# A change to a kernel

A Trainium2 kernel in raw Bass. Each change is traced through the code before it is run; then its result is given, and at the end why.

## The inputs

From the reference program:

~~~python
D_MODEL = 1024
BATCH = 1
SEQ = 512
DEPTH = 1
C_CONV = 512
CONV_WIDTH = 31
RW_HEADS = 8
RW_HEAD_DIM = 64
RW_WIDTH = RW_HEADS * RW_HEAD_DIM
LORA_W = 32
LORA_A = 32
LORA_G = 96
N_BRANCH = 2
PK_HEADS = 8
PK_DIM = 256
PK_HALF = PK_DIM // 2
N_KEYS = 128
N_EXPERTS = N_KEYS * N_KEYS
PK_TOPK = 16
EXPERT_BLOCK = 128
NORM_EPS = 1e-6
LN_EPS = 1e-5
GN_EPS = 64e-5
COL_CONV = 2 * C_CONV
COL_RKV = 3 * RW_WIDTH
COL_LORA = LORA_W + LORA_A + LORA_G
COL_GATE = N_BRANCH * D_MODEL
D_IN = COL_CONV + COL_RKV + COL_LORA + COL_GATE
kernel_name = 'hybrid_conv_rwkv7_peer_block'
_drawn_inputs = setup_inputs
def setup_inputs(seed: int = 0) -> dict:
    key = jax.random.key(seed)
    ks = jax.random.split(key, 40)
    f32 = jnp.float32
    L = DEPTH
    def nrm(k, shape, std):
        return jax.random.normal(k, shape, f32) * std
    def ones_noise(k, shape, base=1.0):
        return base + 0.05 * jax.random.normal(k, shape, f32)
    return {
        'x': jax.random.normal(ks[0], (BATCH, SEQ, D_MODEL), f32),
        'norm_mix_g': ones_noise(ks[1], (L, D_MODEL)),
        'w_in': nrm(ks[2], (L, D_MODEL, D_IN), D_MODEL ** -0.5),
        'conv_dw': nrm(ks[3], (L, CONV_WIDTH, C_CONV), CONV_WIDTH ** -0.5),
        'conv_dw_b': nrm(ks[4], (L, C_CONV), 0.02),
        'conv_ln_g': ones_noise(ks[5], (L, C_CONV)),
        'conv_ln_b': nrm(ks[6], (L, C_CONV), 0.02),
        'conv_pw': nrm(ks[7], (L, C_CONV, D_MODEL), C_CONV ** -0.5),
        'conv_pw_b': nrm(ks[8], (L, D_MODEL), 0.02),
        'rw_mu': jax.random.uniform(ks[9], (L, COL_RKV + COL_LORA), f32),
        'rw_w0': jax.random.uniform(ks[10], (L, RW_WIDTH), f32, -5.0, -1.0),
        'rw_w2': nrm(ks[11], (L, LORA_W, RW_WIDTH), 0.3 * LORA_W ** -0.5),
        'rw_a0': nrm(ks[12], (L, RW_WIDTH), 0.1),
        'rw_a2': nrm(ks[13], (L, LORA_A, RW_WIDTH), LORA_A ** -0.5),
        'rw_g2': nrm(ks[14], (L, LORA_G, RW_WIDTH), LORA_G ** -0.5),
        'rw_k_k': ones_noise(ks[15], (L, RW_WIDTH), 0.85),
        'rw_k_a': ones_noise(ks[16], (L, RW_WIDTH)),
        'rw_r_k': nrm(ks[17], (L, RW_HEADS, RW_HEAD_DIM), 0.1),
        'rw_gn_g': ones_noise(ks[18], (L, RW_WIDTH)),
        'rw_gn_b': nrm(ks[19], (L, RW_WIDTH), 0.02),
        'rw_w_o': nrm(ks[20], (L, RW_WIDTH, D_MODEL), RW_WIDTH ** -0.5),
        'w_out': nrm(ks[21], (L, D_MODEL, D_MODEL), D_MODEL ** -0.5),
        'norm_ffn_g': ones_noise(ks[22], (L, D_MODEL)),
        'peer_wq': nrm(ks[23], (L, D_MODEL, PK_HEADS * PK_DIM), D_MODEL ** -0.5),
        'peer_keys': nrm(ks[24], (L, PK_HEADS, 2, N_KEYS, PK_HALF), PK_HALF ** -0.5),
        'peer_u': nrm(ks[25], (L, N_EXPERTS, D_MODEL), D_MODEL ** -0.5),
        'peer_v': nrm(ks[26], (L, N_EXPERTS, D_MODEL), 0.25),
        'norm_f_g': ones_noise(ks[27], (D_MODEL,)),
    }
def setup_inputs(seed=0):
    import zlib
    import numpy as np
    out = dict(_drawn_inputs(seed))
    spreads = {}
    factors = {'conv_dw_b': 3.136,
     'conv_ln_b': 4.842,
     'conv_pw_b': 3.677,
     'rw_w2': 5.589,
     'rw_a0': 3.529,
     'rw_k_k': 12.095,
     'rw_gn_g': 3.119,
     'rw_gn_b': 15.329,
     'conv_ln_g': 3.101,
     'norm_ffn_g': 3.207}
    for name, (base, spread) in spreads.items():
        noise = np.random.default_rng([zlib.crc32(name.encode()), seed]).standard_normal(out[name].shape)
        drawn = base * np.exp(spread * noise) if base else spread * noise
        out[name] = __import__('jax').numpy.asarray(drawn.astype(out[name].dtype))
    for name, factor in factors.items():
        out[name] = (out[name] * factor).astype(out[name].dtype)
    return out
~~~

## The kernel

This version passes the check below. Parts that the changes do not touch are left out, as marked.

~~~python
from contextlib import ExitStack
import numpy as np
import concourse.bass as bass
from concourse import mybir
F32 = mybir.dt.float32
F32R = mybir.dt.float32r
U32 = mybir.dt.uint32
U16 = mybir.dt.uint16
ALU = mybir.AluOpType
ACT = mybir.ActivationFunctionType
AX = mybir.AxisListType
P = 128
D, T = 1024, 512
DC = D // P
CB = 512 // P
TAPS = 31
HEADS, HD = 8, 64
CHUNK = 64
TT = T // P
LW, LA, LG = 32, 32, 96
# ... lines 21 to 25 left out
C_ID, C_M1024, C_M512, C_HEAD1, C_CENTER, C_IOTA = range(6)
NCONST = 6
# ... lines 28 to 57 left out
SM, SX = 8, 2
# ... lines 59 to 63 left out
def build(nc, xT, xR, consts, smalls, sels, reset, vecs, wlora, wall, w2a2, g2, keysT, uT, u_tab, v_tab, gfrow,
          folds, w_dram, g_dram, gate_dram, y):
    def at(name, kb, shape, dt=F32):
        return nc.alloc_sbuf_tensor_at(name, shape, dt, offset=16512 + int(kb * KB))
    cst = at("cst", 0, [P, NCONST, P])
# ... lines 69 to 91 left out
    xin = at("xin", 159, [P, DC, T])
# ... lines 93 to 95 left out
    wL = at("wL", 149, [P, WSPL, DC, P], F32R)
    wlo = at("wlo", 125, [P, DC, LW + LA + LG])
    wloH = at("wloH", 130.25, [P, DC, LW + LA + LG], F32R)
# ... lines 99 to 105 stand in the diff
    ld = at("ld", 12, [P, CB, P])
    cum = at("cum", 14, [P, CB, P])
    em = at("em", 16, [P, CB, P])
# ... lines 109 to 116 left out
    be = at("be", 131, [P, CB, P])
# ... lines 118 to 152 left out
    sq2 = at("sq2", 66, [P, 2, T])
    rs2 = at("rs2", 70, [P, T])
# ... lines 155 to 196 left out
    ring = [at(f"ring{k}", o, [P, D]) for k, o in enumerate(RING)]
# ... lines 198 to 203 left out
    gfb = at("gfb", 36, [P, D])
    yo = at("yo", 12, [P, TT, D])
    sqj = at("sqj", 28, [P, D])
    def C(i):
        return cst[:, i, :]
# ... lines 209 to 225 left out
    def half(q):
        return slice(HD * q, HD * q + HD)
    def strip(q):
        return slice(XN * q, XN * q + XN)
    def tile(t):
        return slice(t * P, (t + 1) * P)
    def dense(t):
        return slice(t * P, min((t + 1) * P, TN))
# ... lines 234 to 254 left out
    with ExitStack() as ctx:
        def sem(name):
            return ctx.enter_context(nc.semaphore(name))
        units = [ctx.enter_context(nc.psum_tensor(f"unit{i}", [P, 2, 512], F32)) for i in range(4)]
        bank = [units[i // 2][:, i % 2, :] for i in range(8)]
        filled = [sem(f"bank{i}_filled") for i in range(8)]
# ... lines 261 to 268 stand in the diff
        w_loaded = [sem(f"w{i}_loaded") for i in range(WRAW)]
        wh_ready, wl_ready = sem("wh_ready"), sem("wl_ready")
# ... lines 271 to 277 stand in the diff
            "lerp_part", "lora_part", "lora_ready"])
        kk_squared, kk_root, knorm_ready = sem("kk_squared"), sem("kk_root"), sem("knorm_ready")
        cum_ready, exps_ready, affine_ready, rr_ready = (sem(n) for n in [
# ... lines 281 to 288 left out
        gate_loaded = [sem(f"gate{i}_loaded") for i in range(2)]
# ... lines 290 to 297 left out
        u_loaded = [sem(f"u{i}_loaded") for i in range(G)]
        v_loaded = [sem(f"v{i}_loaded") for i in range(G)]
        wg_loaded = [sem(f"wg{i}_loaded") for i in range(2)]
# ... lines 301 to 307 left out
        row_loaded = [sem(f"row{k}_loaded") for k in range(SR)]
# ... lines 309 to 314 left out
        def parts(t):
            return [slice(0, 512), slice(512, D)] if t == DT - 1 else [slice(0, D)]
# ... lines 317 to 332 left out
        def _(pe):
# ... lines 334 to 355 left out
            def mm(out, lhsT, rhs, start=True, stop=True):
                return pe.matmul(out, lhsT, rhs, start=start, stop=stop, skip_group_check=True)
            def mm3(out, lH, lL, rH, rL, first, last):
                mm(out, lH, rH, first, False)
                mm(out, lH, rL, False, False)
                return mm(out, lL, rH, False, last)
            def high_then_low(o, n, xH, xL, k0, k1, parts=None):
                for k in range(k0, k1):
# ... lines 364 to 371 left out
                    x = xL if k < 2 * DC and k % 2 else xH
                    last = mm(o[:, :], w[:, n % WSPL, c, :], x[:, c, :], k == 0, k == 3 * DC - 1)
                return last
# ... lines 375 to 383 stand in the diff
                last = high_then_low(o, n, hH, hL, k0, k1)
                if k1 == 3 * DC:
                    last.then_inc(fill_sem(f"w{n}"), 1)
# ... lines 387 to 391 left out
                first_half(n)
                second_half(n)
            def idle(count, n):
# ... lines 395 to 426 stand in the diff
                    if small:
                        small.pop(0)()
                assert not small
            def key_norms(n, k0, k1):
                u = begin_unit("knorm")
                pe.wait_ge(kk_squared, CB)
                def one(t, i):
                    last = mm(u[:, 0, t * HEADS:(t + 1) * HEADS], sqk[:, i, tile(t)], sel[:, i, :],
# ... lines 435 to 438 left out
            def to_channels(o, col):
                for i in range(CB):
                    for q in range(2):
                        hd = q * CB + i
                        last = mm(o[half(q), i * P:(i + 1) * P], col[:, hd:hd + 1].broadcast_to([P, HD]), C(C_ID))
                return last
            def low_rank(t):
                u = begin_unit(f"zw{t}", f"za{t}")
                for i in range(CB):
                    cols = slice(i * P, (i + 1) * P)
                    last_w = mm(u[:, 0, cols], w2a2_s[0:LW, cols], lwa[0:LW, tile(t)])
                    last_a = mm(u[:, 1, cols], w2a2_s[LW:LW + LA, cols], lwa[LW:LW + LA, tile(t)])
# ... lines 451 to 456 left out
            def products(t, which):
# ... lines 458 to 462 left out
                for k, (name, l, r) in enumerate(names):
                    for i in range(CB):
                        cols = slice(256 * k + HD * i, 256 * k + HD * i + HD)
                        for q, p in ((0, 0), (1, 1), (0, 1), (1, 0)):
                            last = mm(u[half(p), q, cols], f[l][half(q), i, half(p)], f[r][half(q), i, half(p)])
                    last.then_inc(fill_sem(f"{name}{t}"), 1)
                if which == 2:
                    for k in range(2):
                        last = mm(u[:, k, 256:512], C(C_HEAD1), pk[:, 2 * k:2 * k + 2, :])
                    last.then_inc(fill_sem(f"rk{t}"), 1)
            def token_major(t):
                pe.wait_ge(feats_ready, t + 1)
                for parts in ((("nktT", nkt), ("vT", v_in[:, :, tile(t)])), (("beT", be), ("keT", ke))):
                    u = begin_unit(*[f"{name}{t}" for name, _ in parts])
                    for k, (name, src) in enumerate(parts):
                        for i in range(CB):
                            last = pe.transpose(u[:, k, i * P:(i + 1) * P], src[:, i, :], C(C_ID))
                        last.then_inc(fill_sem(f"{name}{t}"), 1)
            def by_head(o, l, r, n=HD):
                for hd in range(HEADS):
                    for p in range(2):
                        last = mm(o[half(p), hd * n:(hd + 1) * n], l[half(p), hd, :], r[half(p), hd, :])
# ... lines 485 to 491 left out
            def blocks_of(u, k, hp, to, l, l_at, r, r_at):
                i, o, s = to[hp]
                assert l_at[hp][1] == r_at[hp][1] == i
                cols = slice(256 * k + HD * (s % 4), 256 * k + HD * (s % 4) + HD)
                return mm(u[half(o), s // 4, cols], l[half(i), l_at[hp][2], :], r[half(i), r_at[hp][2], :])
# ... lines 497 to 609 left out
            def centre(t):
                u = begin_unit(f"gc{t}")
                wait_taken(pe, f"SR{t}")
                mm(u[:, 0, :], C(C_CENTER), yt[:, :, tile(t)]).then_inc(fill_sem(f"gc{t}"), 1)
# ... lines 614 to 647 left out
            for n in range(W_CONV):
                if n == 5:
                    units_free()
                    pe.wait_ge(s_small, 32)
# ... lines 652 to 756 left out
            for d in range(DC):
                n = W_P + d
                pe.wait_ge(wh_ready, n + 1)
                for name, b, c0, xH, xL, ready, per in ((f"pw{d}", 2 * (d % 2), 0, cyH, cyL, cy_ready, 1),
                                                        (f"wo{d}", 2 * (d % 2) + 1, CB, oH, oL, o_ready, 0)):
                    o = begin(name, b)
                    for c in range(CB):
                        if d == 0:
                            pe.wait_ge(ready, c + 1 if per else TT)
                        mm(o[:, :], wH[:, n % WSPL, c0 + c, :], xH[:, c, :], c == 0, False)
                        mm(o[:, :], wH[:, n % WSPL, c0 + c, :], xL[:, c, :], False, False)
                    pe.wait_ge(wl_ready, n + 1)
                    for c in range(CB):
                        last = mm(o[:, :], wL[:, n % WSPL, c0 + c, :], xH[:, c, :], False, c == CB - 1)
# ... lines 771 to 773 left out
            def key_scores(m):
                o = begin(f"sc{m}", 1 + m % 2)
                wait_taken(pe, f"q{m}")
                pe.wait_ge(s_keys, 16)
                for t in range(TT):
                    last = mm(o[:, t * P:(t + 1) * P], qt[:, m % 2, t * P:(t + 1) * P], keys[:, m, :])
                last.then_inc(fill_sem(f"sc{m}"), 1)
            for m in range(2 * PKH):
                project(f"q{m}", 3 + m % 2, W_Q + m, xgH, xgL, None if m else xg_split)
# ... lines 783 to 789 stand in the diff
                last = mm(o[:, t:t + 1], rs2[:, tile(t)], C(C_ID)[:, 0:1], t == 0, t == TT - 1)
            last.then_inc(fill_sem("rt"), 1)
            pe.wait_ge(h_new, 2 * DC)
            for k in range(2):
                o = begin(f"hx{k}", 5 - k)
                for c in range(DC // 2):
                    for q in range(XS):
                        last = mm(o[strip(q), c * P:(c + 1) * P], h2f[:, 4 * k + c, TN:TD], C(C_ID))
                last.then_inc(fill_sem(f"hx{k}"), 1)
            for k in range(2):
                o = begin(f"ht{k}", 6 + k)
                for c in range(DC // 2):
                    last = pe.transpose(o[:, c * P:(c + 1) * P], h2f[:, 4 * k + c, TD:], C(C_ID))
                last.then_inc(fill_sem(f"ht{k}"), 1)
            for k in range(2):
                o = begin(f"xs{k}", 3 * k)
                for c in range(DC // 2):
                    last = pe.transpose(o[:, c * P:(c + 1) * P], x1[:, DT, 4 * k + c, :], C(C_ID))
                last.then_inc(fill_sem(f"xs{k}"), 1)
            def scores(n, s, quarter=None):
                for k in range(3 * DC) if quarter is None else range(6 * quarter, 6 * quarter + 6):
# ... lines 811 to 818 left out
                    last = mm(bank[4 + s][:, 0:TN], u[:, s, c, :], x[:, c, 0:TN], k == 0, k == 3 * DC - 1)
# ... lines 820 to 829 left out
            def across(name, b, src):
                o = begin(name, b)
                for t in range(DT):
                    last = pe.transpose(o[:, tile(t)], src(t), C(C_ID))
# ... lines 834 to 846 left out
            def begin_sum(t):
                for c in range(DC):
                    last = pe.matmul(acc[t][:, c // 4, (c % 4) * P:(c % 4 + 1) * P], x1[:, t, c, :], C(C_ID),
# ... lines 850 to 855 left out
            def beside_w(i, j):
                for b in range(4):
# ... lines 858 to 862 left out
                    for k in range(4):
                        last = mm(o[:, k * P:(k + 1) * P], oh2[:, b, k, :], rh[:, b, k, :])
# ... lines 865 to 874 left out
            def unit(q, g, final=False):
                pe.wait_ge(al_ready, G * q + g + 3)
                wait_low(pe, q, g)
                for t in range(DT):
                    toks = dense(t)
                    for l, r in ((aH, vH), (aH, vL), (aL, vH)):
                        for k in range(2):
                            last = mm(acc[t][0:toks.stop - toks.start, k, :], l[:, g, toks],
                                      r[:, g, k * 512:(k + 1) * 512], False, final)
                    if final and t == DT - 1:
                        pe.wait_ge(row_used, P // SM * 2 * SR)
                        for k in range(2):
                            last = mm(acc[t][P - XN:, k, :], fold[:, :], accX[:, 4 * k:4 * k + 4, :], False, True)
# ... lines 888 to 902 left out
            group(NG - 1, False)
        @block.sync
        def _(sp):
# ... lines 906 to 916 stand in the diff
            for s in range(2, WRAW):
                sp.dma_start(wraw[:, s, :, :], wall[s]).then_inc(w_loaded[s], 16)
            sp.dma_start(w2a2_s[:, :], w2a2).then_inc(s_small, 16)
            sp.dma_start(g2_s[:, :], g2).then_inc(s_small, 16)
# ... lines 921 to 958 left out
            rest = slice(P - XN, P)
# ... lines 960 to 1020 left out
            outs = [(t, cols) for t in (DT, *range(DT)) for cols in parts(t)]
            for n, (t, cols) in enumerate(outs):
                sp.wait_ge(y_ready, n + 1)
                sp.dma_start(y[t, :, cols], yo[:, t, cols]).then_inc(y_stored, 16)
            sp.wait_ge(y_stored, 16 * len(outs))
        @block.scalar
        def _(act):
            def fn(out, in_, f, **kw):
                return act.activation(out, in_, f, **kw)
# ... lines 1030 to 1037 left out
            def split_h(n):
                if n >= NW:
                    return
                act.wait_ge(w_loaded[n % WRAW], 16 * (n // WRAW + 1))
                if n >= WSPL:
                    wait_filled(act, wjob(n - WSPL))
# ... lines 1044 to 1063 stand in the diff
            wait_taken(act, "lora_a")
            fn(lwa[0:LW, :], lwa[0:LW, :], ACT.Tanh).then_inc(lora_ready, 1)
            wait_taken(act, "lora_b")
            fn(lgs[:, :], lgs[:, :], ACT.Sigmoid).then_inc(lora_ready, 1)
            def decay_and_a(t):
# ... lines 1069 to 1076 left out
                for i in range(CB):
                    fn(kn[:, i, :], k_in[:, i, tile(t)], ACT.Copy, scale=vc("kk", i))
# ... lines 1079 to 1082 left out
            def r_scaled(t):
                if t:
                    wait_filled(act, f"rk{t - 1}")
                for i in range(CB):
                    last = fn(pk[:, i, :], r_in[:, i, tile(t)], ACT.Copy, scale=vc("rk", i))
# ... lines 1088 to 1093 left out
            for n in range(W_CONV):
                wait_filled(act, f"w{n}")
                dst = {"k": k_in, "r": r_in, "v": v_in}[KRV[n // CB]]
                fn(dst[:, n % CB, :], ps(f"w{n}")[:, :], ACT.Copy, scale=omu[:, n:n + 1]).then_inc(lerp_part, 1)
                split_h(n + 2)
                if n == 3:
                    for i in range(CB):
                        wait_taken(act, f"w{i}")
                        fn(sqk[:, i, :], k_in[:, i, :], ACT.Square, scale=vc("kk", i)).then_inc(kk_squared, 1)
# ... lines 1103 to 1112 left out
            def after_fill(n):
# ... lines 1114 to 1123 left out
                split_h(n + 2)
            def token_copies(t):
                s = t % 2
                for k, (name, dst) in enumerate((("nktT", nm[s][:, :, 0:HD]), ("vT", v_tok[s][:, :, :]),
                                                 ("beT", bm[s][:, :, 0:HD]), ("keT", ke_tok[s][:, :, :]))):
                    wait_filled(act, f"{name}{t}")
                    fn(heads(dst), pu(f"{name}{t}")[:, k % 2, :].rearrange("p (c q n) -> p q c n", q=2, n=HD),
                       ACT.Copy).then_inc(take_sem(f"{name}{t}"), 1)
            def value_copies(a, b):
                for k, t in enumerate((a, b)):
                    wait_filled(act, f"MV{t}")
                    fn(nm[t % 2][:, :, HD:], pu(f"MV{t}")[:, k, :].rearrange("p (c n) -> p c n", n=HD),
                       ACT.Copy).then_inc(take_sem(f"MV{t}"), 1)
            def inverse_copies(lv, a, b):
                for i, t in enumerate((a, b)):
                    for k, (name, dst) in enumerate((("N", nn), ("NT", nt))):
# ... lines 1140 to 1142 left out
                        cols = 256 * (i if lv in (0, 4) else k)
                        fn(dst[t % 2][:, :, :].rearrange("p (q c) n -> p q (c n)", q=2),
                           pu(f"{name}{lv}_{t}")[:, :, cols:cols + 256], ACT.Copy).then_inc(
                               take_sem(f"{name}{lv}_{t}"), 1)
            def solved_copy(t):
                wait_filled(act, f"WS{t}")
                fn(ws[t % 2][:, :, :].rearrange("p a b -> p (a b)"), pu(f"WS{t}")[:, :, :].rearrange("p a b -> p (a b)"),
                   ACT.Copy).then_inc(take_sem(f"WS{t}"), 1)
            def input_copies(t):
                wait_filled(act, f"Y{t}")
                fn(bst[t % 2][:, :, :, :].rearrange("p a b c -> p a (b c)"), pu(f"B{t}")[:, :, 0:256],
                   ACT.Copy).then_inc(take_sem(f"B{t}"), 1)
                wait_taken(act, f"rk{t}")
                fn(by_chunk(yt, t), pu(f"Y{t}")[:, :, 256:].rearrange("p q (c n) -> p q c n", n=CHUNK),
                   ACT.Copy).then_inc(take_sem(f"Y{t}"), 1)
# ... lines 1158 to 1162 left out
            def centred(t):
# ... lines 1164 to 1167 left out
                fn(gsq[:, :, :], src, ACT.Square).then_inc(ysq_ready, 1)
                fn(yt[:, :, tile(t)], src, ACT.Copy).then_inc(take_sem(f"gc{t}"), 1)
# ... lines 1170 to 1173 left out
            def o_split(t):
                wait_taken(act, f"gg{t}")
                fn(oH[:, :, tile(t)], yt[:, :, tile(t)], ACT.Copy).then_inc(o_high, 1)
# ... lines 1177 to 1238 left out
            for i in range(CB):
                wait_taken(act, "cmean")
                fn(csq[:, i, :], cy[:, i, :], ACT.Square).then_inc(cy_sq, 1)
# ... lines 1242 to 1258 left out
            for i in range(CB):
                act.wait_ge(cy_swish, i + 1)
                fn(cyH[:, i, :], cy[:, i, :], ACT.Copy).then_inc(cy_high, 1)
# ... lines 1262 to 1264 left out
            for d in range(DC):
                wait_filled(act, f"wo{d}")
                split_h(W_P + d + 2)
                act.wait_ge(mixed, d + 1)
                fn(mixH[:, d, :], mm_[:, d % 2, :], ACT.Copy).then_inc(mix_high, 1)
            for d in range(DC):
                wait_filled(act, f"wout{d}")
                split_h(W_OUT + d + 2)
# ... lines 1273 to 1279 stand in the diff
                if m >= 2:
                    wait_filled(act, f"sc{m - 2}")
                fn(qt[:, m % 2, :], ps(f"q{m}")[:, :], ACT.Copy).then_inc(take_sem(f"q{m}"), 1)
                split_h(W_Q + m + 2)
                if m == 0:
                    wait_filled(act, "ms2")
                    root(rs2[:, :], "ms2", 0).then_inc(take_sem("ms2"), 1)
                elif 2 <= m < DC + 2:
                    act.wait_ge(h_new, DC + m - 1)
                    fn(h2H[:, m - 2, 0:TN], h2f[:, m - 2, 0:TN], ACT.Copy).then_inc(h_high, 1)
                if m == 2 * PKH - 2:
                    act.wait_ge(wl_ready, NW)
                    act.wait_ge(u_loaded[0], 16)
                    fn(uH[:, 0, :, :], uraw[:, 0, :, :], ACT.Copy).then_inc(uh_ready, 1)
            wait_filled(act, "rt")
            fn(rtok[:, :], ps("rt")[:, 0:TT], ACT.Copy).then_inc(take_sem("rt"), 1)
            for k in range(2):
                wait_filled(act, f"hx{k}")
                fn(h2X[:, 4 * k:4 * k + 4, :], ps(f"hx{k}").rearrange("p (c n) -> p c n", n=P), ACT.Copy).then_inc(
                    take_sem(f"hx{k}"), 1)
            wait_filled(act, "ht1")
            for name, dst in (("ht", h2T), ("xs", accs)):
                for k in range(2):
                    wait_filled(act, f"{name}{k}")
                    fn(dst[:, k * 512:(k + 1) * 512], ps(f"{name}{k}")[:, :], ACT.Copy).then_inc(
                        take_sem(f"{name}{k}"), 1)
            def u_high(n, lap, slot):
# ... lines 1307 to 1309 left out
                fn(uH[:, slot % 2, :, :], uraw[:, slot, :, :], ACT.Copy).then_inc(uh_ready, 1)
# ... lines 1311 to 1331 left out
            def across_copy(j, name):
                wait_filled(act, name)
                fn(et[:, j, :], ps(name)[:, 0:TD], ACT.Copy).then_inc(take_sem(name), 1)
# ... lines 1335 to 1353 left out
            def w_batches(i, j):
                for b in range(4):
                    act.wait_ge(wmm_done, 4 + 16 * i + 4 * j + b + 1)
                    o = 4 * (4 * (j % 2) + b)
                    fn(wst[:, 1 - j // 2, :, o:o + 4].rearrange("p e t -> p t e"),
                       bank[6 + b % 2][:, :].rearrange("p (t e) -> p t e", t=4), ACT.Copy).then_inc(wst_ready, 1)
# ... lines 1360 to 1372 left out
            def a_high(q, g):
                act.wait_ge(act_ready, G * q + g + 1 + G)
                act.wait_ge(unit_done, G * q + g + 1)
                fn(aH[:, g, :], af[:, g % 2, :], ACT.Copy).then_inc(ah_ready, 1)
            def v_high(q, g):
                act.wait_ge(v_loaded[g], 16 * q + 16)
                act.wait_ge(unit_done, G * q + g + 1)
                fn(vH[:, g, :], vraw[:, g, :], ACT.Copy).then_inc(vh_ready, 1)
# ... lines 1381 to 1410 left out
            def square_sum(n, t, src):
                if n:
                    act.wait_ge(squared, n)
                fn(sqj[:, :], src, ACT.Square, accum_out=ssq[:, t:t + 1]).then_inc(squared, 1)
                act.wait_ge(squared, n + 1)
                fn(rsf[:, t:t + 1], ssq[:, t:t + 1], ACT.Sqrt, bias=vc("eps", 0), scale=1.0 / D).then_inc(rooted, 1)
# ... lines 1417 to 1422 left out
        def _(dve):
# ... lines 1424 to 1431 left out
            def split_l(n):
                if n >= NW:
                    return
                dve.wait_ge(wh_ready, n + 1)
                if n == 2:
# ... lines 1437 to 1457 stand in the diff
            wait_taken(dve, "ms1")
            dve.reciprocal(root4[:, :], root4[:, :]).then_inc(inverse4, 1)
            dve.wait_ge(rs_spread, 1)
            for c in range(DC + 1):
                if c < DC:
                    stt(h[:, c, :], xin[:, c, :], vc("gmix", c), bank[3][:, :], ALU.mult, ALU.mult).then_inc(h_new, 1)
                if c:
                    dve.wait_ge(h_high, c)
# ... lines 1466 to 1472 stand in the diff
            lerp("lora_a", lwa[0:LW + LA, :], LW + LA, vc("mua", 0, 1, LW + LA), lora_part, 1, take_sem("lora_a"))
            lerp("lora_b", lgs[0:LG, :], LG, vc("mub", 0, 1, LG), lora_part, 2, take_sem("lora_b"))
            def features_a(t):
# ... lines 1476 to 1478 left out
                tick(dve.tensor_tensor_scan(flat(cum[:, :, :]), rst[:, :], flat(ld[:, :, :]), 0.0, ALU.mult, ALU.add))
                after()
                tt(ld[:, :, :], cum[:, :, :], ld[:, :, :], ALU.subtract).then_inc(cum_ready, 1)
# ... lines 1482 to 1557 left out
            def part(name, k):
                return pu(name)[:, :, 256 * k:256 * k + 256].rearrange("p q (c n) -> p q c n", n=HD)
            def masks(t, which):
                s = t % 2
                if which == 0:
                    wait_filled(dve, f"MT{t}")
                    tt(heads(nn[s][:, :, :]), part(f"M{t}", 0), small(S_E1), ALU.mult).then_inc(take_sem(f"M{t}"), 1)
                    tt(heads(lt[s][:, :, :]), part(f"MT{t}", 1), small(S_STRICT), ALU.mult).then_inc(
# ... lines 1566 to 1573 left out
                elif which == 2:
                    wait_filled(dve, f"rb{t}")
                    for k, (name, dst, m) in enumerate((("ak", mak[s][:, :, :], S_STRICT),
                                                        ("rb", bm[s][:, :, HD:], S_INCL))):
                        tt(heads(dst), part(f"{name}{t}", k), small(m), ALU.mult).then_inc(take_sem(f"{name}{t}"), 1)
                else:
                    wait_filled(dve, f"rk{t}")
                    tt(heads(mrk[s][:, :, :]), part(f"rq{t}", 0), small(S_INCL), ALU.mult).then_inc(
# ... lines 1582 to 1597 left out
            def transfers(t, mark):
# ... lines 1599 to 1601 left out
                tt(trans[t % 2][:, :, :, :], src[:, :, :, 0:HD], trans[t % 2][:, :, :, :], ALU.add).then_inc(
                    take_sem(f"at{t}"), 1)
                tt(by_chunk(r_in, t), src[:, :, :, HD:], by_chunk(r_in, t), ALU.add).then_inc(take_sem(f"rt{t}"), 1)
            def chained(c):
# ... lines 1606 to 1610 left out
                tt(flat(state[(c + 1) % 4][:, :, :]), pu(f"CH{c}")[:, 0, 0:256], flat(bst[t % 2][:, p, :, :]),
                   ALU.add).then_inc(take_sem(f"CH{c}"), 1)
            def state_added(t):
# ... lines 1614 to 1620 left out
                tt(dst, src, dst, ALU.add).then_inc(take_sem(f"SR{t}"), 1)
# ... lines 1622 to 1638 left out
            def o_low(t):
                dve.wait_ge(o_high, t + 1)
                tt(oL[:, :, tile(t)], yt[:, :, tile(t)], oH[:, :, tile(t)], ALU.subtract).then_inc(o_ready, 1)
# ... lines 1642 to 1732 left out
            for i in range(CB):
                last = tt(cy[:, i, :], cy[:, i, :], pu("cmean")[:, 0, :], ALU.subtract)
# ... lines 1735 to 1758 left out
            for i in range(CB):
                dve.wait_ge(cy_high, i + 1)
                tt(cyL[:, i, :], cy[:, i, :], cyH[:, i, :], ALU.subtract).then_inc(cy_ready, 1)
# ... lines 1762 to 1764 left out
            def mix_low(d):
                dve.wait_ge(mix_high, d + 1)
                tt(mixL[:, d, :], mm_[:, d % 2, :], mixH[:, d, :], ALU.subtract).then_inc(mix_ready, 1)
            for d in range(DC):
# ... lines 1769 to 1772 left out
                stt(ma[:, :], ps(f"pw{d}")[:, :], vc("pwb", d), sga[:, d % 2, :], ALU.add, ALU.mult).then_inc(
# ... lines 1774 to 1780 left out
                tt(mm_[:, d % 2, :], ma[:, :], mb[:, :], ALU.add).then_inc(mixed, 1)
                split_l(W_P + d + 2)
                mix_low(d)
            for d in range(DC):
                dve.wait_ge(xr_loaded, 16)
                wait_filled(dve, f"wout{d}")
                tt(x1[:, :, d, :], by_tile(ps(f"wout{d}")), x1[:, :, d, :], ALU.add).then_inc(take_sem(f"wout{d}"), 1)
                if d < DC - 1:
                    split_l(W_OUT + d + 2)
                dve.wait_ge(xg_high, d + 1)
                stt(by_tile(xgL[:, d, :]), x1[:, :, d, :], vc("gffn", d), by_tile(xgH[:, d, :]), ALU.mult,
                    ALU.subtract).then_inc(xg_split, 1)
# ... lines 1793 to 1800 stand in the diff
            for m in range(2 * PKH):
                if m < DC:
                    stt(by_tile(h2f[:, m, :]), x1[:, :, m, :], vc("gffn", m), by_tile(rs2[:, :]), ALU.mult, ALU.mult).then_inc(h_new, 1)
# ... lines 1804 to 1826 left out
            def gates_below_best():
                tick(dve.tensor_copy(gsum[:, :, :], best[:, :, :, 0]))
                after()
                tt(rows, rows, bc(flat_sum, TOPK), ALU.subtract).then_inc(best_sub, 1)
            def gates_divided():
                dve.wait_ge(best_exp, 1)
                tick(dve.tensor_reduce(flat_sum, rows, AX.X, ALU.add))
# ... lines 1834 to 1841 left out
            tick(dve.tensor_copy(iow[:, :, :], bc(C(C_IOTA)[:, 0:TOPK], PKH)))
            for t in range(TT):
                tick(tt(cand[:, :, 0:NTOP].rearrange("p h (a b) -> p h a b", b=TOPK),
                        bc2(tv[:, t, 0, :, 0:TOP_I], TOPK), bc1(tv[:, t, 1], TOP_I), ALU.add))
                tick(tt(cand[:, :, NTOP:].rearrange("p h (a b) -> p h a b", b=LOW_J),
                        bc2(tv[:, t, 0, :, TOP_I:], LOW_J), bc1(tv[:, t, 1, :, 0:LOW_J], TOPK - TOP_I), ALU.add))
# ... lines 1848 to 1866 left out
                tick(stt(c1[:, 0, :], cpart[:, 1, :], float(-skipped), cpart[:, 0, :], ALU.add, ALU.max))
                after()
                tick(stt(cdown[:, 0, :], c1[:, 0, :], float(-TOPK), cflat, ALU.mult, ALU.add))
# ... lines 1870 to 1899 left out
            for t, dst in ((DT, idx), (DT - 1, idxt)):
                stt(dst[:, :], ee[:, t, 0, :], float(NK), ee[:, t, 1, :], ALU.mult, ALU.add).then_inc(idx_ready, 1)
            def u_low(n, slot):
                dve.wait_ge(uh_ready, n + 1)
                tt(uL[:, slot % 2, :, :], uraw[:, slot, :, :], uH[:, slot % 2, :, :], ALU.subtract).then_inc(
# ... lines 1905 to 1937 left out
            def a_low(q, g):
                dve.wait_ge(ah_ready, G * q + g + 1)
                tt(aL[:, g, :], af[:, g % 2, :], aH[:, g, :], ALU.subtract).then_inc(al_ready, 1)
            def v_low(q, g):
# ... lines 1942 to 1944 left out
                tt(vL[:, g, :], vraw[:, g, :], vH[:, g, :], ALU.subtract).then_inc(vl_dve, 1)
# ... lines 1946 to 1956 left out
            def add_row(i, k):
# ... lines 1958 to 1961 left out
                row, total = (ring[k][:, :], accs[:, :]) if k < SM else (by_chunk_of_d(ring[k]), accX)
                stt(total, row, spa[:, k:k + 1], total, ALU.mult, ALU.add).then_inc(row_used, 1)
# ... lines 1964 to 2017 left out
            for n, t in enumerate((DT, *range(DT))):
# ... lines 2019 to 2022 left out
                for cols in parts(t):
                    stt(yo[:, t, cols], src[:, cols], rsf[:, t:t + 1], gfb[:, cols], ALU.mult, ALU.mult).then_inc(
                        y_ready, 1)
        @block.gpsimd
        def _(pool):
# ... lines 2028 to 2031 left out
            def load_gates(d):
# ... lines 2033 to 2035 left out
                else:
                    wait_taken(pool, f"pw{d - 2}")
# ... lines 2038 to 2045 stand in the diff
                    wait_filled(pool, "CH5")
                    load_gates(0)
# ... lines 2048 to 2055 left out
            pool.dma_start(keys[:, :, :], keysT).then_inc(s_keys, 16)
            for m in range(2 * PKH - 2):
# ... lines 2058 to 2060 left out
                pool.tensor_tensor(wL[:, n % WSPL, :, :], wraw[:, n % WRAW, :, :], wH[:, n % WSPL, :, :],
                                   ALU.subtract).then_inc(wl_ready, 1)
                if 2 <= m < DC + 2:
                    pool.wait_ge(h_high, DC + m - 1)
                    pool.tensor_tensor(h2L[:, m - 2, 0:TN], h2f[:, m - 2, 0:TN], h2H[:, m - 2, 0:TN],
                                       ALU.subtract).then_inc(h_split, 1)
            def u_low(n, slot):
                pool.wait_ge(uh_ready, n + 1)
                pool.tensor_tensor(uL[:, slot % 2, :, :], uraw[:, slot, :, :], uH[:, slot % 2, :, :],
                                   ALU.subtract).then_inc(ul_ready, 1)
# ... lines 2071 to 2086 left out
            def hots(i, steps=4):
# ... lines 2088 to 2090 left out
                for j in range(steps):
                    for b in range(4):
                        pool.wait_ge(wmm_done, 16 * i + 4 * j + b + 1)
                        pool.sem_inc(batch_begun, 1)
                        for k in range(POOL_HOT):
                            tok = 16 * j + 4 * b + k
                            ins = pool.tensor_scalar(oh2[:, b, k, :], C(C_IOTA), e2s[:, tok:tok + 1], None,
# ... lines 2098 to 2106 left out
            def v_low(q, g):
                pool.wait_ge(vh_ready, G * q + g + 1)
                pool.tensor_tensor(vL[:, g, :], vraw[:, g, :], vH[:, g, :], ALU.subtract).then_inc(vl_pool, 1)
# ... lines 2110 to 2151 left out
def kernel(x, norm_mix_g, w_in, conv_dw, conv_dw_b, conv_ln_g, conv_ln_b, conv_pw, conv_pw_b,
# ... lines 2153 to 2178 left out
    cols = {"gmix": columns(norm_mix_g[0]), "dw": dw, "dwb": columns(conv_dw_b[0]), "lng": columns(conv_ln_g[0]),
# ... lines 2180 to 2184 left out
    consts, smalls, sels, reset = constants()
# ... lines 2186 to 2216 left out
~~~

## The check

Each version is built for the chip and then run in the instruction-level simulator with its race detector on. The run must end, and the outputs must be finite and agree with the reference within bounds. A version can fail by a data race, a semaphore race, a deadlock, NaN or inf, wrong values, a read of memory that it has not written, or a refusal by the build. The simulator fills memory that was never written with NaN and refuses most reads of bytes that still belong to an earlier tile.

## Change 1, to the kernel above

~~~diff
--- before.py
+++ after.py
@@ -99,7 +99,7 @@
     wloL = at("wloL", 135.5, [P, DC, LW + LA + LG], F32R)
     sq = at("sq", 191, [P, DC, T])
     root4 = at("root4", 80.90625, [P, TT])
-    rs = at("rs", 179, [P, T])
+    per_d = at("per_d", 80.9375, [P, 1])
     sqk = at("sqk", 181, [P, CB, T])
     gst = at("gst", 135, [P, 2, T])
     sgb = at("sgb", 139, [P, T])
@@ -261,8 +261,8 @@
         taken = [sem(f"bank{i}_taken") for i in range(8)]
         turn = {}
         fills, takes = [0] * 8, [0] * 8
-        s_cst, s_lora, s_small, s_keys = (sem(n) for n in
-                                          ["cst_loaded", "lora_loaded", "small_loaded", "keys_loaded"])
+        s_cst, s_small, s_keys = (sem(n) for n in ["cst_loaded", "small_loaded", "keys_loaded"])
+        s_lora = [sem(f"lora{i}_loaded") for i in range(2)]
         s_x = [sem(f"x{i}_loaded") for i in range(4)]
         s_first, inverse4, rs_spread = sem("first_loaded"), sem("inverse4"), sem("rs_spread")
         sum_grown = sem("sum_grown")
@@ -271,7 +271,7 @@
         wloh_ready, wlol_ready = sem("wloh_ready"), sem("wlol_ready")
         dve_order, pool_order = sem("dve_order"), sem("pool_order")
         h_new, h_high, h_split = sem("h_new"), sem("h_high"), sem("h_split")
-        sq_ready = sem("sq_ready")
+        sq_ready, sq_even, sq_odd = sem("sq_ready"), sem("sq_even"), sem("sq_odd")
         xg_high, xg_split = sem("xg_high"), sem("xg_split")
         zero_ready, idle_ready = sem("zero_ready"), sem("idle_ready")
         lerp_part, lora_part, lora_ready = (sem(n) for n in [
@@ -375,9 +375,9 @@
             def project(name, b, n, xH, xL, parts=None):
                 o = begin(name, b)
                 high_then_low(o, n, xH, xL, 0, 3 * DC, parts).then_inc(fill_sem(name), 1)
-            def mean_square(name, b, total, nth):
+            def mean_square(name, b, total):
                 o = begin(name, b)
-                pe.wait_ge(sum_grown, (nth + 1) * DC)
+                pe.wait_ge(sum_grown, DC)
                 mm(o[:, :], C(C_M1024), total[:, :]).then_inc(filled[b], 1)
             def piece(n, k0, k1):
                 o = begin(f"w{n}", 6 + n % 2) if k0 == 0 else bank[6 + n % 2]
@@ -395,32 +395,38 @@
                 for _ in range(count):
                     mm(bank[7][:, 0:n], zeros[:, 0:P], zeros[:, 0:n])
             pe.wait_ge(idle_ready, 1)
-            idle(9, T)
-            pe.wait_ge(s_first, 32)
+            idle(4, T)
             o = begin("ms1", 0)
-            pe.wait_ge(sum_grown, DC)
-            for t in range(TT):
-                last = mm(o[:, t:t + 1], rs[:, tile(t)], C(C_M1024)[:, 0:1], t == 0, t == TT - 1)
+            for c in range(DC):
+                pe.wait_ge(sq_odd if c % 2 else sq_even, c // 2 + 1)
+                for t in range(TT):
+                    last = mm(o[:, t:t + 1], sq[:, c, tile(t)], per_d[:, :], c == 0 and t == 0,
+                              c == DC - 1 and t == TT - 1)
+                if c < DC - 1 and c % 2:
+                    idle(1, 256)
             last.then_inc(fill_sem("ms1"), 1)
             idle(1, 256)
+            pe.wait_ge(s_first, 32)
             pe.wait_ge(inverse4, 1)
             for t in range(TT):
                 last = pe.transpose(bank[3][:, tile(t)], root4[:, t:t + 1].broadcast_to([P, P]), C(C_ID))
             last.then_inc(rs_spread, 1)
-            idle(3, T)
-            pe.wait_ge(wlol_ready, 1)
+            idle(2, 384)
             lora = [(begin(name, b)[0:n, :], slice(lo, lo + n))
                     for name, b, lo, n in (("lora_a", 1, 0, LW + LA), ("lora_b", 2, LW + LA, LG))]
             for c in range(DC):
                 pe.wait_ge(h_high, c + 1)
+                pe.wait_ge(wloh_ready, c // 4 + 1)
                 for o, cols in lora:
                     mm(o, wloH[:, c, cols], hH[:, c, :], c == 0, False)
+                pe.wait_ge(wlol_ready, c // 4 + 1)
+                for o, cols in lora:
                     mm(o, wloL[:, c, cols], hH[:, c, :], False, False)
                 pe.wait_ge(h_split, c + 1)
                 last_a, last_b = [mm(o, wloH[:, c, cols], hL[:, c, :], False, c == DC - 1) for o, cols in lora]
             last_a.then_inc(fill_sem("lora_a"), 1)
             last_b.then_inc(fill_sem("lora_b"), 1)
-            pe.wait_ge(s_cst, 48)
+            pe.wait_ge(s_cst, 64)
             def among(n, k0, k1, small):
                 for k in range(k0, k1):
                     piece(n, k, k + 1)
@@ -783,7 +789,7 @@
                 if m:
                     key_scores(m - 1)
                 else:
-                    mean_square("ms2", 7, rs2, 1)
+                    mean_square("ms2", 7, rs2)
             key_scores(2 * PKH - 1)
             o = begin("rt", 5)
             for t in range(TT):
@@ -906,11 +912,14 @@
             for i in range(4):
                 part = slice(2 * i, 2 * i + 2)
                 sp.dma_start(xin[:, part, :], xT[:, part, :]).then_inc(s_x[i], 16)
-            sp.dma_start(cst[:, :, :], consts).then_inc(s_first, 16)
+            sp.dma_start(cst[:, C_ID, :], consts[:, C_ID, :]).then_inc(s_first, 16)
             sp.dma_start(vec[:, :], vecs).then_inc(s_first, 16)
-            sp.dma_start(wlo[:, :, :], wlora).then_inc(s_lora, 16)
+            for k in range(2):
+                part = slice(4 * k, 4 * k + 4)
+                sp.dma_start(wlo[:, part, :], wlora[:, part, :]).then_inc(s_lora[k], 16)
             for s in range(2):
                 sp.dma_start(wraw[:, s, :, :], wall[s]).then_inc(w_loaded[s], 16)
+            sp.dma_start(cst[:, 1:, :], consts[:, 1:, :]).then_inc(s_cst, 16)
             sp.dma_start(sml[:, :, :], smalls).then_inc(s_cst, 16)
             sp.dma_start(sel[:, :, :], sels).then_inc(s_cst, 16)
             sp.dma_start(rst[:, :], reset).then_inc(s_cst, 16)
@@ -1044,20 +1053,23 @@
                 fn(wH[:, n % WSPL, :, :], wraw[:, n % WRAW, :, :], ACT.Copy).then_inc(wh_ready, 1)
             act.wait_ge(zero_ready, 1)
             fn(root4[:, 0:1], glu[:, 0, 0:1], ACT.Sqrt)
-            for c in range(DC):
-                if c % 2 == 0:
-                    act.wait_ge(s_x[c // 2], 16)
-                fn(sq[:, c, :], xin[:, c, :], ACT.Square).then_inc(sq_ready, 1)
-            act.wait_ge(s_lora, 16)
-            fn(wloH[:, :, :], wlo[:, :, :], ACT.Copy).then_inc(wloh_ready, 1)
+            for c in range(0, DC, 2):
+                act.wait_ge(s_x[c // 2], 16)
+                fn(sq[:, c, :], xin[:, c, :], ACT.Square).then_inc(sq_even, 1)
             wait_filled(act, "ms1")
             act.wait_ge(s_first, 32)
             fn(root4[:, :], ps("ms1")[:, 0:TT], ACT.Sqrt, bias=vc("eps", 0)).then_inc(take_sem("ms1"), 1)
-            split_h(0)
-            split_h(1)
+            def lora_high(part):
+                act.wait_ge(s_lora[part], 16)
+                fn(wloH[:, 4 * part:4 * part + 4, :], wlo[:, 4 * part:4 * part + 4, :], ACT.Copy).then_inc(wloh_ready, 1)
+            lora_high(0)
             for c in range(DC):
                 act.wait_ge(h_new, c + 1)
                 fn(hH[:, c, :], h[:, c, :], ACT.Copy).then_inc(h_high, 1)
+                if c == 0:
+                    lora_high(1)
+                if c in (3, 6):
+                    split_h(c // 3 - 1)
             for name, dst, n, col in (("lora_a", lwa, LW + LA, 12), ("lora_b", lgs, LG, 13)):
                 wait_filled(act, name)
                 fn(dst[0:n, :], ps(name)[0:n, :], ACT.Copy, scale=omu[0:n, col:col + 1]).then_inc(lora_part, 1)
@@ -1273,7 +1285,7 @@
                 wait_taken(act, f"wout{d}")
                 fn(by_tile(xgH[:, d, :]), x1[:, :, d, :], ACT.Copy, scale=vc("gffn", d)).then_inc(xg_high, 1)
                 if d >= 2:
-                    act.wait_ge(sum_grown, DC + d - 1)
+                    act.wait_ge(sum_grown, d - 1)
                 fn(by_tile(sq2[:, d % 2, :]), x1[:, :, d, :], ACT.Square).then_inc(sq_ready, 1)
             for m in range(2 * PKH):
                 wait_filled(act, f"q{m}")
@@ -1437,21 +1449,19 @@
                     dve.wait_ge(wl_ready, n)
                 tt(wL[:, n % WSPL, :, :], wraw[:, n % WRAW, :, :], wH[:, n % WSPL, :, :], ALU.subtract).then_inc(
                     wl_ready, 1)
+            dve.memset(per_d[:, :], 1.0 / D)
             dve.memset(zeros[:, :], 0.0).then_inc(idle_ready, 1)
             dve.memset(glu[:, :, 0:TAPS - 1], 0.0).then_inc(zero_ready, 1)
-            def grow_sum(nth, total, sqt, c):
-                dve.wait_ge(sq_ready, nth * DC + c + 1)
+            def grow_sum(total, sqt, c):
+                dve.wait_ge(sq_ready, c + 1)
                 if c:
-                    dve.wait_ge(sum_grown, nth * DC + c)
+                    dve.wait_ge(sum_grown, c)
                     tt(total[:, :], total[:, :], sqt[:, c % 2, :], ALU.add).then_inc(sum_grown, 1)
                 else:
                     dve.tensor_copy(total[:, :], sqt[:, 0, :]).then_inc(sum_grown, 1)
-            dve.wait_ge(sq_ready, 2)
-            tt(rs[:, :], sq[:, 0, :], sq[:, 1, :], ALU.add).then_inc(sum_grown, 2)
-            for c in range(2, DC):
-                dve.wait_ge(sq_ready, c + 1)
-                dve.wait_ge(sum_grown, c)
-                tt(rs[:, :], rs[:, :], sq[:, c, :], ALU.add).then_inc(sum_grown, 1)
+            for c in range(1, DC, 2):
+                dve.wait_ge(s_x[c // 2], 16)
+                tt(sq[:, c, :], xin[:, c, :], xin[:, c, :], ALU.mult).then_inc(sq_odd, 1)
             dve.wait_ge(s_first, 32)
             tick(tsc(omka[:, :], vc("ka", 0, CB), -1.0, 1.0, ALU.mult, ALU.add))
             tick(tsc(omu[:, :], vc("mu", 0, 14), -1.0, 1.0, ALU.mult, ALU.add))
@@ -1466,7 +1476,7 @@
                     tt(hL[:, c - 1, :], h[:, c - 1, :], hH[:, c - 1, :], ALU.subtract).then_inc(h_split, 1)
             for n in range(2):
                 split_l(n)
-            dve.wait_ge(s_cst, 48)
+            dve.wait_ge(s_cst, 64)
             def lerp(name, dst, n, mu, part, nth, done):
                 dve.wait_ge(part, nth)
                 stt(dst[:, 1:], ps(name)[0:n, 0:T - 1], mu, dst[:, 1:], ALU.mult, ALU.add).then_inc(done, 1)
@@ -1793,8 +1803,8 @@
                 if d == DC - 1:
                     split_l(W_OUT + d + 2)
                 if d:
-                    grow_sum(1, rs2, sq2, d - 1)
-            grow_sum(1, rs2, sq2, DC - 1)
+                    grow_sum(rs2, sq2, d - 1)
+            grow_sum(rs2, sq2, DC - 1)
             wait_taken(dve, "ms2")
             tick(dve.reciprocal(rs2[:, :], rs2[:, :]))
             after()
@@ -2038,8 +2048,11 @@
                     wait_taken(pool, f"wo{d - 2}")
                 pool.dma_start(sga[:, d % 2, :], gate_dram[2 * d]).then_inc(gate_loaded[d % 2], 16)
                 pool.dma_start(sgw[:, d % 2, :], gate_dram[2 * d + 1]).then_inc(gate_loaded[d % 2], 16)
-            pool.wait_ge(wloh_ready, 1)
-            pool.tensor_tensor(wloL[:, :, :], wlo[:, :, :], wloH[:, :, :], ALU.subtract).then_inc(wlol_ready, 1)
+            for k in range(2):
+                part = slice(4 * k, 4 * k + 4)
+                pool.wait_ge(wloh_ready, k + 1)
+                pool.tensor_tensor(wloL[:, part, :], wlo[:, part, :], wloH[:, part, :], ALU.subtract).then_inc(
+                    wlol_ready, 1)
             for n in range(W_GATE, W_P):
                 store_gate(n)
                 if n == 31:
~~~

### Trace

1. The hunks, in order.
 - Buffers: `rs` (179 KB) goes; `per_d` [P, 1] arrives at 80.9375 KB.
 - Semaphores: `s_lora` becomes a list of two; `sq_even` and `sq_odd` are added.
 - `mean_square` loses `nth` and waits `sum_grown` at `DC`.
 - PE start: ms1 (bank 0) accumulates straight from `sq` with `per_d`; idle counts shrink; the lora loop (banks 1 and 2) takes waits per half; `s_cst` goes from 48 to 64. The ms2 call loses an argument.
 - SP: the identity is loaded on `s_first`, the other constants on `s_cst`; `wlo` is loaded in two halves.
 - ACT: squares only even c; `wloH` in halves; `split_h(0)` and `split_h(1)` move into the hH loop; the later `sum_grown` wait drops by DC.
 - DVE: memset of `per_d`; `grow_sum` without `nth`; odd squares; `s_cst` at 64.
 - Pool: `wloL` in halves.

2. `per_d` placement. `root4` starts at 80.90625 × 1024 = 82848 and takes 4 × 4 = 16 bytes, ending at 82864. `per_d` starts at 80.9375 × 1024 = 82880 and takes 4 bytes. It is 4-byte aligned and clear of `root4`. Whether another tensor covers byte 82880 lies in declarations that are left out. No printed declaration does: `sq2` (66 to 70) and `rs2` (70 to 72) end below it.

3. Is `per_d` written before PE reads it? `dve.memset(per_d[:, :], 1.0 / D)` precedes `dve.memset(zeros[:, :], 0.0).then_inc(idle_ready, 1)`, and PE does `pe.wait_ge(idle_ready, 1)` before anything else printed there. The increment is on the second memset. The Trainium skill's PSUM page gives the Vector queue as strict FIFO, and its Vector page says the next op does not start until the pipe empties, a statement it limits: it is no visibility fence for a following op on that engine. Here the reader is PE, behind a whole later memset and a semaphore. 1/1024 is exact in fp32. Closed.

4. Square counts. ACT runs c = 0, 2, 4, 6 with waits on `s_x[0]` to `s_x[3]`, so `sq_even` reaches 1, 2, 3, 4. DVE runs c = 1, 3, 5, 7 with the same four waits, so `sq_odd` reaches 1 to 4. PE waits `c // 2 + 1`: c = 0 needs even 1, c = 1 odd 1, c = 4 even 3, c = 7 odd 4. All match, each semaphore has one incrementing engine, and the written slices of `sq` are disjoint. The DVE multiply has two SBUF inputs that are the same slice, so they start in the same quadrant.

5. Does bank 0 accumulate correctly? Start is true only at c = 0, t = 0. Per the Trainium skill's PSUM page that clears the bits of the whole 2 KiB bank on the written quadrants. At c = 0, t = 1 to 3 find clear bits and overwrite; from c = 1 on, all four columns have set bits and add. The stationary `sq[:, c, tile(t)]` is 128 × 128, the moving operand [128, 1], the output [128, 1]: the sum over 1024 channels divided by D, one column per token tile. The interleaved `idle(1, 256)` after c = 1, 3, 5 writes bank 7 only, so its start flag does not touch bank 0. After c = 7 no idle runs before `last.then_inc(fill_sem("ms1"), 1)`, and `last` is the t = 3 matmul of c = 7. Closed by the bank number.

6. Who may overwrite `sq` (191 to 207 KB) now that PE is its reader? The `h` writes come after `dve.wait_ge(rs_spread, 1)`, which PE signals after ms1. ACT's `root4` write, `wloH`, `hH` and `wH` writes all follow `wait_filled(act, "ms1")`. The omka and omu writes on DVE run before that wait, as does the SP traffic; where those buffers lie is left out. They were not ordered behind the sum's end by a cross-engine wait on SP before either, and no printed address puts them at 191.

7. `xin` readers. DVE later reads every c in `stt(h[:, c, :], xin[:, c, :], ...)`. The removed chain through `sq_ready` used to show that the loads had landed; now DVE itself waits all four `s_x` at 16 in the odd loop. `bank[3]` is covered by `rs_spread`. Closed.

8. Constants split. Before `s_cst`, PE uses only `C(C_ID)` in the four transposes, now after `pe.wait_ge(s_first, 32)`; ms1 no longer reads C_M1024. `s_first` has two DMAs (identity, vec) and is waited only at 32. `s_cst` has four (`cst[:, 1:, :]`, sml, sel, rst) and is waited at 64 on PE and DVE, the full total, so no partial count can be met by the wrong DMA. C_HEAD1, C_CENTER and the later C_M1024 on PE follow that wait; `iow` on DVE follows its own. Pool reads C_IOTA in `hots` after `wmm_done`, raised far downstream of PE. Dest and source shapes agree: [128, 128] and [128, 5, 128]. Are there further `s_cst` waits at 48? None is printed.

9. Lora halves. Each `s_lora[k]` takes one DMA of 16, and ACT waits `s_lora[part]` at 16 before writing chunks 0 to 3 or 4 to 7. Pool waits `wloh_ready` at 1 and 2 and raises `wlol_ready` to 1 and 2. PE needs `c // 4 + 1`: c = 0 to 3 need 1, c = 4 to 7 need 2. The byte ranges of `wlo` (125 to 130), `wloH` (130.25 to 135.25) and `wloL` (135.5 to 140.5) are disjoint. Each lora bank starts on the wloH·hH product at c = 0 and stops on the wloH·hL product at c = 7; all three products are still added once per c.

10. Could the new order on ACT deadlock? ACT: c = 0 waits `h_new` 1, writes hH[0], then `lora_high(1)` waits only on a DMA. At c = 3 `split_h(3 // 3 - 1)` is `split_h(0)`; at c = 6 it is `split_h(1)`; both wait only on `w_loaded`, DMAs issued without a wait, and skip the WSPL branch. DVE at trip c first raises `h_new` to c + 1, then waits `h_high` at c. ACT needs `h_new` c + 1 for hH[c], so the two advance alternately to c = 7, and DVE's trip 8 waits `h_high` 8. `split_l(0)` and `split_l(1)` come after, with `wh_ready` 1 and 2 raised by then. PE waits on these and nobody in this loop waits on PE. Closed.

11. Is the start-up chain free of a cycle? PE's ms1 needs the squares and `idle_ready`; ACT's root needs ms1 and `s_first`; DVE's reciprocal needs ms1 taken; PE's transposes need `inverse4`; `h` needs `rs_spread`. ACT reaches `wait_filled(act, "ms1")` after four squares, and DVE reaches its wait after four products. Linear.

12. Second mean square. `grow_sum(rs2, sq2, c)` waits `sq_ready` c + 1, raised only by the sq2 squares now. c = 0 copies and raises `sum_grown` to 1; c = 7 gives 8 = DC, PE's wait. ACT at d = 2 waits 1, meaning sq2 slot 0 has been consumed by c = 0; at d = 5 it waits 4, after c = 3 consumed slot 1; at d = 7 it waits 6, after c = 5. DVE calls `grow_sum(d - 1)` in trip d, so ACT's wait at d is fed by DVE trip d - 1, and DVE trip d needs ACT's xg_high for d, issued before that wait. No cycle. An unseen wait on the old totals would hang; none is printed.

13. Semaphores rise by three (`s_lora` by one, two square counters); the total cannot be formed from what is printed.

14. Forecast. No fault follows from the printed lines. The riskiest new access is PE reading `sq` and `per_d` directly; `pe.wait_ge(sq_odd if c % 2 else sq_even, c // 2 + 1)` and `pe.wait_ge(idle_ready, 1)` close it. The residual risk is an unseen tensor at 80.9375 KB or an unseen wait. The version should pass.

Verdict before the run: it passes the check (chance of passing: 88 in 100).

### Result

The version passed the check. It also gave the right result on a Trainium2 chip.

## Why change 1 passed

A near version failed with a semaphore race:

~~~text
SemaphoreRace: Activation (I-6538) waits for semaphore $117 lora_loaded >= 16, which can be met by SP (I-6008) (incremented it to 16) and also by SP (I-6009) (incremented it to 32): on hardware the wait may pass after either.
~~~

From that version to this one:

~~~diff
--- before.py
+++ after.py
@@ -262,6 +262,6 @@
         turn = {}
         fills, takes = [0] * 8, [0] * 8
-        s_cst, s_lora, s_small, s_keys = (sem(n) for n in
-                                          ["cst_loaded", "lora_loaded", "small_loaded", "keys_loaded"])
+        s_cst, s_small, s_keys = (sem(n) for n in ["cst_loaded", "small_loaded", "keys_loaded"])
+        s_lora = [sem(f"lora{i}_loaded") for i in range(2)]
         s_x = [sem(f"x{i}_loaded") for i in range(4)]
         s_first, inverse4, rs_spread = sem("first_loaded"), sem("inverse4"), sem("rs_spread")
@@ -915,6 +915,7 @@
             sp.dma_start(cst[:, C_ID, :], consts[:, C_ID, :]).then_inc(s_first, 16)
             sp.dma_start(vec[:, :], vecs).then_inc(s_first, 16)
-            for part in (slice(0, 4), slice(4, DC)):
-                sp.dma_start(wlo[:, part, :], wlora[:, part, :]).then_inc(s_lora, 16)
+            for k in range(2):
+                part = slice(4 * k, 4 * k + 4)
+                sp.dma_start(wlo[:, part, :], wlora[:, part, :]).then_inc(s_lora[k], 16)
             for s in range(2):
                 sp.dma_start(wraw[:, s, :, :], wall[s]).then_inc(w_loaded[s], 16)
@@ -1060,5 +1061,5 @@
             fn(root4[:, :], ps("ms1")[:, 0:TT], ACT.Sqrt, bias=vc("eps", 0)).then_inc(take_sem("ms1"), 1)
             def lora_high(part):
-                act.wait_ge(s_lora, 16 * part + 16)
+                act.wait_ge(s_lora[part], 16)
                 fn(wloH[:, 4 * part:4 * part + 4, :], wlo[:, 4 * part:4 * part + 4, :], ACT.Copy).then_inc(wloh_ready, 1)
             lora_high(0)
~~~

The easiest place to break was the split of the `wlo` load. Two halves now arrive by two DMAs issued back to back on SP, and ACT starts on the first while the second may be in flight. `s_lora = [sem(f"lora{i}_loaded") for i in range(2)]` keeps it right: each semaphore receives one increment of 16, and `act.wait_ge(s_lora[part], 16)` can be met by that half's DMA alone.

The near version sent both halves to one `s_lora` and waited `16 * part + 16`. The message names the outcome: Activation (I-6538) waits `lora_loaded >= 16`, which SP (I-6008) or SP (I-6009) can meet. The rule is in the message, and the Trainium skill's DMA page gives the reason: each of up to 16 engines posts its own +1, and completion is not in issue order. A count of 16 may therefore mix increments of both DMAs, so part of chunks 0 to 3 could still be stale when `wloH` is made. What the near version does on a chip: not run.

Waits on the full total are safe with a shared semaphore: `s_cst` has four DMAs and is waited at 64, `s_first` has two and is waited at 32. The new direct reads by PE hold through `sq_even`, `sq_odd` and `idle_ready`.

The trace in hindsight. The forecast was right. Step 9 decided it: "Each `s_lora[k]` takes one DMA of 16"; step 8 had given the principle, a full total that no wrong DMA can meet.

Step 6 is false in one phrase: "ACT's `root4` write" follows `wait_filled(act, "ms1")`. There are two, and `fn(root4[:, 0:1], glu[:, 0, 0:1], ACT.Sqrt)` comes before it. It is harmless to `sq`: `root4` ends at byte 82864 and `sq` starts at 191 KB.

Steps 2 and 6 rested on left-out declarations, step 10 on the value of `WSPL`, step 12 on unseen waits and step 13 on the unseen semaphore total. The pass settles that the check finds no fault there.

To carry over. When one load is split into several DMAs so that a consumer can start on the first part, check that each partial wait has a semaphore that only that part's DMA increments, or that every increment the wait does not count is ordered after the wait or after the increments it counts; without that order, a shared semaphore is safe only when waited at the full total.
